# A change to a kernel

A Trainium2 kernel in raw Bass. Each change is traced through the code before it is run; then its result is given, and at the end why.

## The inputs

From the reference program:

~~~python
D_MODEL = 1024
BATCH = 1
SEQ = 256
DEPTH = 2
CHUNK = 64
N_A_LAYERS = DEPTH // 2
N_B_LAYERS = DEPTH - N_A_LAYERS
N_DENSE_LAYERS = (DEPTH + 1) // 2
N_MOE_LAYERS = DEPTH // 2
A_QK_DIM = 64
A_V_DIM = 2 * A_QK_DIM
A_HEADS = D_MODEL // (2 * A_QK_DIM)
A_QK_WIDTH = A_HEADS * 2 * A_QK_DIM
A_V_WIDTH = A_HEADS * A_V_DIM
B_HEAD_DIM = 64
B_Q_HEADS = D_MODEL // B_HEAD_DIM
B_KV_HEADS = 4
B_GROUP = B_Q_HEADS // B_KV_HEADS
WINDOW = 128
WINDOW_CHUNKS = WINDOW // CHUNK
BAND = WINDOW_CHUNKS * CHUNK
N_BUCKETS = 32
MAX_DISTANCE = 128
N_BIAS_HEADS = B_Q_HEADS
D_FF = 2816
N_EXPERTS = 8
TOP_K = 2
D_EXPERT = 3584
Q_BLOCK = 128
MOE_BLOCK = 256
ADA_SCALE = 0.5
EPS = 1e-6
NEG_INF = -1e30
kernel_name = "yoco_diffattn_swa_sink_moe_encoder"
_drawn_inputs = setup_inputs
def setup_inputs(seed: int = 0) -> dict:
    key = jax.random.key(seed)
    ks = iter(jax.random.split(key, 40))
    D = D_MODEL
    def w(shape, fan_in, scale=1.0):
        return jax.random.normal(next(ks), shape, jnp.float32) * (scale * fan_in ** -0.5)
    def gain(shape):
        return 1.0 + 0.05 * jax.random.normal(next(ks), shape, jnp.float32)
    def small(shape, s):
        return s * jax.random.normal(next(ks), shape, jnp.float32)
    return {
        "x": jax.random.normal(next(ks), (BATCH, SEQ, D), jnp.float32),
        "c": jax.random.normal(next(ks), (BATCH, D), jnp.float32),
        "ada_w": w((DEPTH, D, 6 * D), D, ADA_SCALE),
        "ada_b": small((DEPTH, 6 * D), 0.02),
        "norm_attn": gain((DEPTH, D)),
        "norm_ffn": gain((DEPTH, D)),
        "rel_bias": small((N_BUCKETS, N_BIAS_HEADS), 0.5),
        "a_w_qkv": w((N_A_LAYERS, D, 2 * A_QK_WIDTH + A_V_WIDTH), D),
        "a_q_norm": gain((N_A_LAYERS, A_QK_DIM)),
        "a_k_norm": gain((N_A_LAYERS, A_QK_DIM)),
        "a_lambda": small((N_A_LAYERS, 4, A_QK_DIM), 0.1),
        "a_subln": gain((N_A_LAYERS, A_V_DIM)),
        "a_w_o": w((N_A_LAYERS, A_V_WIDTH, D), A_V_WIDTH),
        "kv_ada_w": w((D, 2 * D), D, ADA_SCALE),
        "kv_ada_b": small((2 * D,), 0.02),
        "kv_norm": gain((D,)),
        "kv_w": w((D, 2 * B_KV_HEADS * B_HEAD_DIM), D),
        "kv_k_norm": gain((B_HEAD_DIM,)),
        "b_w_q": w((N_B_LAYERS, D, B_Q_HEADS * B_HEAD_DIM), D),
        "b_q_norm": gain((N_B_LAYERS, B_HEAD_DIM)),
        "b_sinks": small((N_B_LAYERS, B_Q_HEADS), 0.5),
        "b_w_o": w((N_B_LAYERS, B_Q_HEADS * B_HEAD_DIM, D), B_Q_HEADS * B_HEAD_DIM),
        "ffn_w_in": w((N_DENSE_LAYERS, D, 2 * D_FF), D),
        "ffn_w_out": w((N_DENSE_LAYERS, D_FF, D), D_FF),
        "moe_router_w": w((N_MOE_LAYERS, D, N_EXPERTS), D),
        "moe_router_b": small((N_MOE_LAYERS, N_EXPERTS), 0.01),
        "moe_w_in": w((N_MOE_LAYERS, N_EXPERTS, D, 2 * D_EXPERT), D),
        "moe_w_out": w((N_MOE_LAYERS, N_EXPERTS, D_EXPERT, D), D_EXPERT),
    }
def setup_inputs(seed=0):
    import zlib
    import numpy as np
    out = dict(_drawn_inputs(seed))
    spreads = {}
    factors = {'norm_attn': 3.619,
     'a_q_norm': 5.012,
     'a_k_norm': 6.124,
     'a_subln': 2.823,
     'kv_ada_b': 4.77,
     'kv_norm': 3.817,
     'kv_k_norm': 7.118,
     'b_q_norm': 8.0,
     'b_sinks': 8.0,
     'moe_router_b': 13.69}
    for name, (base, spread) in spreads.items():
        noise = np.random.default_rng([zlib.crc32(name.encode()), seed]).standard_normal(out[name].shape)
        drawn = base * np.exp(spread * noise) if base else spread * noise
        out[name] = __import__('jax').numpy.asarray(drawn.astype(out[name].dtype))
    for name, factor in factors.items():
        out[name] = (out[name] * factor).astype(out[name].dtype)
    return out
~~~

## The kernel

This version passes the check below. Parts that the changes do not touch are left out, as marked.

~~~python
import math
from contextlib import ExitStack
import concourse.bass as bass
import numpy as np
from concourse import mybir
ALU = mybir.AluOpType
ACT = mybir.ActivationFunctionType
AX = mybir.AxisListType.X
F32 = mybir.dt.float32
F32R = mybir.dt.float32r
I32 = mybir.dt.int32
P = 128
D = 1024
KT = D // P
TB = 2
# ... lines 16 to 24 left out
N_EXP = 8
D_EXP = 3584
EC = 512
E_STEPS = D_EXP // EC
# ... lines 29 to 42 left out
U_MOE = U_BO + KT
E_IN = KT
E_OUT = EC // P
E_UNITS = E_IN + E_OUT
MOE_STEPS = N_EXP * E_STEPS
U_END = U_MOE + MOE_STEPS * E_UNITS
MOD0 = (0, 1, 2, 3, 4, 6)
MOD1 = (0, 1, 2, 3, 4, 5)
# ... lines 51 to 55 left out
CST_IDENT, CST_TRI, CST_IOTA, CST_ONES, CST_LOWER = 0, 128, 256, 384, 512
CST_COLS = 512 + N_EXP * N_EXP
class Units:
    def __init__(self, first, turn=0, per_turn=0):
        assert per_turn % RAW_SLOTS == 0
        self.first, self.turn, self.per = first, turn, per_turn
    def raw(self, k):
        return (self.first + k) % RAW_SLOTS
    def split(self, k):
        return (self.first + k) % SPLIT_SLOTS
    def count(self, k):
        return self.turn * self.per + (self.first + k) if self.per else self.first + k
    def landed(self, k):
        n = 16 * ((self.first + k) // RAW_SLOTS + 1)
        return self.turn * (16 * self.per // RAW_SLOTS) + n if self.per else n
class Chain:
    def __init__(self, engine, sem):
        self.engine, self.sem, self.n, self.base = engine, sem, 0, None
    def __call__(self, instruction):
        instruction.then_inc(self.sem, 1)
        self.n += 1
        self.engine.wait_ge(self.sem, self.n if self.base is None else self.base + self.n)
def chunk_dynamic(turn):
    return not isinstance(turn, int)
def trunk(nc, t):
    ctx = ExitStack()
    with ctx:
        def sb(name, shape, dtype=F32):
            return ctx.enter_context(nc.sbuf_tensor(name, shape, dtype))
        def sem(name):
            return ctx.enter_context(nc.semaphore(name))
        WRAW = sb("WRAW", [P, RAW_SLOTS, UNIT])
        WHI = sb("WHI", [P, SPLIT_SLOTS, UNIT], F32R)
        WLO = sb("WLO", [P, SPLIT_SLOTS, UNIT], F32R)
        MOD = sb("MOD", [P, 9, D])
        SHR = sb("SHR", [P, 4 * D])
        X = sb("X", [P, TB, D])
        H = sb("H", [P, TB, D])
        HT_HI = sb("HT_HI", [P, KT, TB * P], F32R)
        HT_LO = sb("HT_LO", [P, KT, TB * P], F32R)
# ... lines 96 to 98 left out
        W4 = sb("W4", [P, D])
        S = sb("S", [P, 2, 2, 256])
        CST = sb("CST", [P, CST_COLS])
# ... lines 102 to 108 left out
        wr_lo = sb("wr_lo", [P, KT * N_EXP], F32R)
        rb = sb("rb", [P, N_EXP])
        ss = sb("ss", [P, TB, 16])
        nx = sb("nx", [P, TB, 2])
        sm = sb("sm", [P, S_BUFS, 16])
# ... lines 114 to 120 stand in the diff
        iota = CST[:, CST_IOTA:CST_IOTA + P]
        ones = CST[:, CST_ONES:CST_ONES + P]
        ADA = SHR[:, :].rearrange("p (s n) -> p s n", s=ADA_SLOTS)
# ... lines 124 to 140 left out
        KBT = MOD[:, 7, :].rearrange("p (j k) -> p j k", j=4)
        KV = MOD[:, 8, :].rearrange("p (i n) -> p i n", i=TB)
# ... lines 143 to 156 stand in the diff
            return ap.bitcast(F32)
        w_landed = [sem(f"w_landed{r}") for r in range(RAW_SLOTS)]
# ... lines 159 to 161 left out
        w_used = sem("w_used")
# ... lines 163 to 168 left out
        cst_landed = sem("cst_landed")
# ... lines 170 to 187 left out
        h_ready = sem("h_ready")
# ... lines 189 to 215 left out
        r_shift = sem("r_shift")
        r_exp = sem("r_exp")
# ... lines 218 to 226 stand in the diff
        xt_ready = sem("xt_ready")
# ... lines 228 to 236 stand in the diff
        x_v = t["x"].rearrange("b (i p) d -> p (b i) d", p=P)
        out_v = t["out"].rearrange("b (i p) d -> p (b i) d", p=P)
        ffin_v = t["ffn_w_in"].rearrange("l (u k p) (c f) -> (l u) p k c f", k=2, p=P, c=2)
        ein_v = t["moe_w_in"].rearrange("l e (k p) (c j f) -> (l e) j k p c f", p=P, c=2, j=E_STEPS)
# ... lines 241 to 250 stand in the diff
            with nc.allow_non_contiguous_dma(reason="short rows of c"):
                sp.dma_start(condT[:, :], t["c"].rearrange("b (p k) -> p (b k)", p=P)).then_inc(c_landed, 16)
            sp.wait_ge(mod_clear, 1)
            sp.dma_start(MOD[0:1, 0:2, :], t["ada_b"][0:1, 0:2 * D].rearrange("o (c n) -> o c n", c=2)
                         ).then_inc(modb_first, 16)
            sp.dma_start(X[:, :, :], x_v).then_inc(x_landed, 16)
            sp.dma_start(CST[:, :], t["cst"]).then_inc(cst_landed, 16)
            sp.wait_ge(ada_used, 2 * KT - 1)
            def load(u, k, src, first_round=False, dst_shape=None):
                if not first_round:
                    sp.wait_ge(w_lo, u.count(k - RAW_SLOTS) + 1)
                dst = WRAW[:, u.raw(k), :]
                if dst_shape is not None:
                    dst = dst.rearrange(*dst_shape[0], **dst_shape[1])
                sp.dma_start(dst, src).then_inc(w_landed[u.raw(k)], 16)
# ... lines 266 to 273 left out
            def ff_load_in(u, k0, s):
                for k in range(FF_IN):
                    sp.wait_ge(w_lo, u.count(k0 + k - RAW_SLOTS) + 1)
                    r = u.raw(k0 + k)
                    for kt, landed in enumerate((w_landed[r], w_landed_b[r])):
                        sp.dma_start(WRAW[:, r, kt * 512:kt * 512 + 512].rearrange("p (c f) -> p c f", c=2),
                                     ffin_v[k][:, kt, :, bass.ds(s * FC, FC)]).then_inc(landed, 16)
# ... lines 281 to 305 left out
            def moe_loads(p):
                base = U_MOE + p * MOE_STEPS * E_UNITS
                e_load_in(Units(base), 0, 0, 0)
                base += E_IN
                with sp.Fori(0, N_EXP - 1) as e:
# ... lines 311 to 316 left out
                    e_load_out(u, E_IN, e * E_STEPS + (E_STEPS - 1))
                e = N_EXP - 1
                with sp.Fori(0, E_STEPS - 1) as j:
                    u = Units(base, e * E_STEPS + j, E_UNITS)
# ... lines 321 to 337 stand in the diff
                for k in range(KT):
                    n = chunk * KT + k
                    if not (first and k < ADA_SLOTS):
                        pool.wait_ge(ada_used, turn * KT + (n - ADA_SLOTS + 1) if chunk_dynamic(turn)
# ... lines 342 to 345 left out
            for rows in (MOD[:, 2:5, :], MOD[:, 6, :]):
                pool.memset(rows, 0.0).then_inc(mod_cleared, 1)
# ... lines 348 to 350 left out
            pool.dma_start(MOD[0:1, 6, :], t["ada_b"][0:1, 5 * D:6 * D]).then_inc(modb_landed, 16)
            for c in range(1, ADA_EARLY):
                ada_load(c, t["ada_w"][0], c * D)
            for j in range(TOEP_SLOTS):
                pool.wait_ge(toep_dram[j], 16 * (NBIAS // TOEP_SLOTS + (j < NBIAS % TOEP_SLOTS)))
            pool.wait_ge(ada_used, ADA_EARLY * KT)
            bias_src = bass.AP(TOEP, P - 1, [[SPAN - 1, P], [P * SPAN, NBIAS], [1, 2 * P]])
            pool.dma_start(BIAS, bias_src).then_inc(bias_landed, 16)
            pool.wait_ge(bias_landed, 16)
            pool.memset(BIAS[0:64, :, 192:256], NEG).then_inc(bias_masked, 1)
            pool.wait_ge(attn["A"]["pt_psum"], TB * HEADS)
            pool.dma_start(GB, t["norm_ffn"][0:1, :].partition_broadcast(P)).then_inc(gain_landed, 16)
            pool.wait_ge(h_ready, 2 * TB)
            for rows in (MOD[:, 0:2, :], MOD[:, 5, :], MOD[:, 7:9, :]):
                pool.memset(rows, 0.0).then_inc(mod_cleared, 1)
            pool.wait_ge(h_ready, 3 * TB)
# ... lines 367 to 384 left out
            pool.memset(BIAS[0:64, :, 192:256], NEG).then_inc(bias_masked, 1)
            pool.memset(BIAS[0:64, :, 0:64], NEG).then_inc(bias_masked, 1)
# ... lines 387 to 406 stand in the diff
            def pair(b):
                return PS[:, b:b + 2, :].rearrange("p b n -> p (b n)")
            def hi(u, *units):
                for k in units:
                    act.wait_ge(w_landed[u.raw(k)], u.landed(k))
                    if u.first + k >= SPLIT_SLOTS:
                        act.wait_ge(w_used, u.count(k - SPLIT_SLOTS) + 1)
                    nc.scalar.activation(WHI[:, u.split(k), :], WRAW[:, u.raw(k), :], ACT.Copy
                                         ).then_inc(w_hi, 1)
            def hi_ff_in(u, units, turn, s0=False):
                first_step = [Units(U_FF).raw(k) for k in range(FF_IN)]
                for k in units:
                    r = u.raw(k)
                    act.wait_ge(w_landed_b[r], 16 if s0 else turn * 16 + (32 if r in first_step else 16))
# ... lines 421 to 437 left out
            def mod_rows(slot, bank, halves_before):
                act.wait_ge(mod_sum, halves_before + 2)
                nc.scalar.activation(MOD[:, slot, :], pair(bank), ACT.Copy).then_inc(mod_ready, 2)
            def ht_his(use, scale=None):
                for b in range(4):
                    act.wait_ge(ht_psum, 4 * use + b + 1)
                    nc.scalar.activation(
                        HT_HI[:, 2 * b:2 * b + 2, :].rearrange("p k s -> p (k s)"), PS[:, b, :], ACT.Copy,
                        **({} if scale is None else dict(scale=scale))).then_inc(ht_hi, 1)
            def transposed(first, dst_of, col, banks, total):
                for n, bank in enumerate(banks):
                    act.wait_ge(total, first + n + 1)
                    nc.scalar.activation(dst_of(n), PS[:, bank, :], ACT.Copy, scale=gcol[:, col:col + 1]
                                         ).then_inc(qkt_ready if total is qkt_psum else kbt_ready, 1)
# ... lines 452 to 495 left out
            small = [
# ... lines 497 to 567 left out
            def mod_half(slot, chunk, half):
                act.wait_ge(mod_sum, chunk * 2 + (2 * ADA_EARLY + 1 + half))
                row = MOD[:, bass.ds(slot, 1), half * 512:half * 512 + 512].rearrange("p o n -> p (o n)")
                nc.scalar.activation(row, PS[:, 3, :], ACT.Copy).then_inc(mod_ready, 1)
# ... lines 572 to 600 left out
            act.wait_ge(w_used, U_BQ)
# ... lines 602 to 609 left out
            act.wait_ge(w_used, U_BO)
# ... lines 611 to 616 left out
            nc.scalar.activation(wr_hi[:, :], wr[:, :], ACT.Copy).then_inc(wr_hi_ready, 1)
# ... lines 618 to 623 left out
            nc.scalar.activation(by_expert, PS[0:N_EXP, 4, 0:TB * P], ACT.Copy).then_inc(r_sbuf, 1)
            act.wait_ge(r_shift, 1)
            nc.scalar.activation(rt[:, 3, :], rt[:, 3, :], ACT.Exp).then_inc(r_exp, 1)
# ... lines 627 to 636 stand in the diff
                        act.wait_ge(w_used, last)
                    nc.scalar.activation(XT_HI.rearrange("p k s -> p (k s)"), pair(5), ACT.Copy
                                         ).then_inc(xt_hi, 1)
                def silu(u, k):
                    act.wait_ge(w_used, u.count(k) + 1)
                    nc.scalar.activation(ESIL, PS[:, 0, :], ACT.Silu).then_inc(e_silu, 1)
                def at(s):
                    act.wait_ge(e_at_psum, s + (steps0 + 1))
                    nc.scalar.activation(AT_HI[:, :], PS[:, 2, :], ACT.Copy).then_inc(e_at_hi, 1)
                def step(u, s):
                    hi(u, *range(0, 7))
# ... lines 648 to 656 stand in the diff
                base += E_IN
                silu(Units(base), -1)
                with act.Fori(0, N_EXP - 1) as e:
# ... lines 660 to 678 stand in the diff
        def _(dve):
            chain = Chain(dve, dve_chain)
            V_ = nc.vector
            def bc(ap, n):
                return ap.unsqueeze(2).broadcast_to([ap.shape[0], ap.shape[1], n])
            def lo(u, *units):
                for k in units:
                    dve.wait_ge(w_hi, u.count(k) + 1)
                    V_.tensor_tensor(WLO[:, u.split(k), :], WRAW[:, u.raw(k), :],
                                     f32(WHI[:, u.split(k), :]), ALU.subtract).then_inc(w_lo, 1)
            def products(n0, row, ks):
                for k in ks:
# ... lines 691 to 693 left out
                    V_.scalar_tensor_tensor(row, ADA[:, k % ADA_SLOTS, :], condT[:, k:k + 1], row,
                                            ALU.mult, ALU.add).then_inc(ada_used, 1)
# ... lines 696 to 705 left out
            def fold(scale_slot, scale, gains):
# ... lines 707 to 710 left out
                V_.scalar_tensor_tensor(MOD[:, scale_slot, :], scale, 1.0, GB,
                                        ALU.add, ALU.mult).then_inc(gain_used, 1)
            def norm(scale_slot, shift, gains):
                dve.wait_ge(gain_used, gains)
                for i in range(TB):
                    chain(V_.scalar_tensor_tensor(H[:, i, :], X[:, i, :], nx[:, i, 1:2], MOD[:, scale_slot, :],
                                                  ALU.mult, ALU.mult))
                    V_.tensor_tensor(H[:, i, :], H[:, i, :], shift, ALU.add
                                     ).then_inc(h_ready, 1)
            def ht_los(use, scale=None):
                for b in range(4):
                    dve.wait_ge(ht_hi, 4 * use + b + 1)
                    dst = HT_LO[:, 2 * b:2 * b + 2, :].rearrange("p k s -> p (k s)")
                    high = f32(HT_HI[:, 2 * b:2 * b + 2, :].rearrange("p k s -> p (k s)"))
                    if scale is None:
                        V_.tensor_tensor(dst, PS[:, b, :], high, ALU.subtract).then_inc(ht_lo, 1)
# ... lines 727 to 729 left out
            def head_norm(count, heads, width, src_of, dst_of, done, squares_wide=None):
                for i in range(TB):
                    dve.wait_ge(sq_ready, count + i + 1)
                    chain(V_.tensor_reduce(ss[:, i, 0:heads],
                                           W4[:, 0:heads * width].rearrange("p (h d) -> p h d", h=heads),
                                           axis=AX, op=ALU.add))
# ... lines 736 to 789 left out
            def pair(b):
                return PS[:, b:b + 2, :].rearrange("p b n -> p (b n)")
# ... lines 792 to 894 left out
            dve.wait_ge(w_used, U_KV)
# ... lines 896 to 918 left out
            dve.wait_ge(w_used, U_MOE)
# ... lines 920 to 922 left out
            norm(MOD1[4], MOD[:, MOD1[3], :], 5)
            ht_los(6)
            lo(u, 20, 21)
            def tok_e(n):
# ... lines 927 to 933 stand in the diff
            shape4 = [P, TB, N_EXP, N_EXP]
            above = W4[:, 0:128].rearrange("p (i e f) -> p i e f", i=TB, e=N_EXP)
            equal = W4[:, 128:256].rearrange("p (i e f) -> p i e f", i=TB, e=N_EXP)
            other, own = logits.unsqueeze(2).broadcast_to(shape4), logits.unsqueeze(3).broadcast_to(shape4)
            lower = CST[:, CST_LOWER:].rearrange("p (e f) -> p e f", e=N_EXP).unsqueeze(1).broadcast_to(shape4)
# ... lines 939 to 945 left out
            V_.tensor_tensor(ex, logits, bc(small[:, 0:2], N_EXP), ALU.subtract).then_inc(r_shift, 1)
# ... lines 947 to 951 left out
            chain(V_.tensor_tensor(wt, ex, bc(small[:, 4:6], N_EXP), ALU.mult))
            dve.wait_ge(pos_psum, 1)
            chain(V_.tensor_copy(rt[:, 5, :], PS[:, 6, 0:16]))
            chain(V_.tensor_reduce(small[0:1, 6:7], PS[0:1, 6, 16:24], axis=AX, op=ALU.max))
            V_.tensor_scalar(flag[:, :], small[0:1, 6:7], float(P), None, ALU.is_gt).then_inc(flag_ready, 1)
            def moe(p):
                steps0 = MOE_STEPS * p
                if p:
                    chain(V_.tensor_scalar(rt[:, 5, :], rt[:, 5, :], -float(P), None, ALU.add))
                for e in range(N_EXP):
# ... lines 962 to 972 stand in the diff
                                     f32(XT_HI.rearrange("p k s -> p (k s)")), ALU.subtract).then_inc(xt_ready, 1)
                def act(s):
                    dve.wait_ge(e_silu, s + (steps0 + 1))
                    V_.tensor_tensor(EACT, ESIL, PS[:, 1, :], ALU.mult).then_inc(e_act, 1)
# ... lines 977 to 1028 stand in the diff
                return nc.tensor.matmul(out, a, b, start=start, stop=stop)
            def split_mm(out, a_hi, a_lo, w_hi_ap, w_lo_ap, start, stop):
                mm(out, a_hi, w_hi_ap, start, False)
                mm(out, a_hi, w_lo_ap, False, False)
                return mm(out, a_lo, w_hi_ap, False, stop)
            def split_ready(u, k):
                pe.wait_ge(w_lo, u.count(k) + 1)
            def project(u, k0, bank):
                for k in range(KT):
                    split_ready(u, k0 + k)
                    s = u.split(k0 + k)
                    for i in range(TB):
                        rows = slice(i * P, i * P + P)
# ... lines 1042 to 1045 left out
                    last.then_inc(w_used, 1)
            def ht_transposes(src, ready, counts):
                for i in range(TB):
                    pe.wait_ge(ready, counts[i])
                    for k in range(KT):
                        at = (k % 2) * 256 + i * P
# ... lines 1052 to 1062 left out
            def attention(a):
                sems = attn[a]
                def logits(n):
# ... lines 1066 to 1068 left out
                    for m in range(2):
                        rows = slice(m * 64, m * 64 + 64)
# ... lines 1071 to 1076 left out
                def transposes(n):
# ... lines 1078 to 1081 left out
                    for m in range(1 if a == "A" else 2):
                        for kt in range(i + 1):
                            at = m * 256 + kt * P
# ... lines 1085 to 1152 left out
            def f_in(u, k0, ks, first, last):
                for k in ks:
                    split_ready(u, k0 + k)
                    s = u.split(k0 + k)
                    for kt in range(2):
                        cols, kk = slice(kt * 512, kt * 512 + 512), 2 * k + kt
                        for i in range(TB):
                            rows = slice(i * P, i * P + P)
# ... lines 1161 to 1170 left out
            def f_out(u, k0, c, start, stop):
                split_ready(u, k0)
                s = u.split(k0)
                for i in range(TB):
                    rows = slice(c * 256 + i * P, c * 256 + i * P + P)
# ... lines 1176 to 1181 left out
            def mod_half(slot, chunk, half):
# ... lines 1183 to 1185 left out
                row = MOD[:, bass.ds(slot, 1), half * 512:half * 512 + 512].rearrange("p o n -> p (o n)")
# ... lines 1187 to 1221 left out
            for k in range(KT // 2):
                split_ready(u, k)
                s = u.split(k)
                for kt in range(2):
                    cols, kk = slice(kt * 512, kt * 512 + 512), 2 * k + kt
                    for i in range(TB):
                        rows = slice(i * P, i * P + P)
                        last = split_mm(PS[:, 4 + i, :], HT_HI[:, kk, rows], HT_LO[:, kk, rows], WHI[:, s, cols],
                                        WLO[:, s, cols], kk == 0, kk == KT - 1)
                last.then_inc(w_used, 1)
# ... lines 1232 to 1235 left out
            for b in range(2):
                for j in (2 * b, 2 * b + 1):
                    for i in range(TB):
                        at = (j % 2) * 256 + i * P
# ... lines 1240 to 1264 left out
            m0, m1 = rt[:, 2, 0:N_EXP], rt[:, 2, N_EXP:2 * N_EXP]
            mm(PS[:, 6, 0:8], tri, m0)
            mm(PS[:, 6, 8:16], ones, m0, True, False)
            mm(PS[:, 6, 8:16], tri, m1, False, True)
            mm(PS[:, 6, 16:24], ones, m0, True, False)
# ... lines 1270 to 1285 stand in the diff
                        split_ready(u, k)
                        s = u.split(k)
# ... lines 1288 to 1296 left out
                        last.then_inc(w_used, 1)
# ... lines 1298 to 1302 left out
                def e_out(u, k0, s, start, stop):
                    pe.wait_ge(e_at, s + (steps0 + 1))
                    for c in range(4):
                        split_ready(u, k0 + c)
                        slot, rows = u.split(k0 + c), slice(c * P, (c + 1) * P)
                        for half in range(2):
                            cols = slice(half * 512, half * 512 + 512)
                            last = split_mm(PS[:, 3 + half, :], AT_HI[:, rows], AT_LO[:, rows],
# ... lines 1311 to 1349 stand in the diff
                    expert(e)
# ... lines 1351 to 1365 stand in the diff
        "a_lambda", "a_subln", "a_w_o", "kv_ada_w", "kv_ada_b", "kv_norm", "kv_w", "kv_k_norm", "b_w_q",
        "b_q_norm", "b_sinks", "b_w_o", "ffn_w_in", "ffn_w_out", "moe_router_w", "moe_router_b", "moe_w_in",
# ... lines 1368 to 1403 left out
~~~

## The check

Each version is built for the chip and then run in the instruction-level simulator with its race detector on. The run must end, and the outputs must be finite and agree with the reference within bounds. A version can fail by a data race, a semaphore race, a deadlock, NaN or inf, wrong values, a read of memory that it has not written, or a refusal by the build. The simulator fills memory that was never written with NaN and refuses most reads of bytes that still belong to an earlier tile. The race detector takes semaphore waits and drains, with what follows from them, as order. Queue order serves between TensorE's matmuls and transposes, except in the row-tile case below; on another engine it does not order a compute instruction's write after an earlier compute instruction's read, whatever the distance. It also counts as data races, when nothing orders them, two engines on one PSUM bank and 32-partition quadrant, reads included; two matmuls from different row tiles of one tiling mode into one bank and quadrant; and two Pool instructions in which different Q7 cores both read or both write the same 16 partitions, the cores being counted from each operand's start partition. A wait on an engine's compute instruction covers its earlier compute instructions. Most reads of SBUF or PSUM bytes last written under another tensor's name are refused, padding included.

## Change 1, to the kernel above

~~~diff
--- before.py
+++ after.py
@@ -114,7 +114,14 @@
         neglam = sb("neglam", [P, 4])
         rt = sb("rt", [P, 8, TB * N_EXP])
         flag = sb("flag", [1, 1], I32)
+        tokid = sb("tokid", [P, TB])
+        slot_tok = sb("slot_tok", [P, N_EXP], I32)
+        tok_row = sb("tok_row", [P, TB * 2], I32)
+        tok_w = sb("tok_w", [P, TB * 2])
+        pick = sb("pick", [P, 3, TB * N_EXP])
         PS = ctx.enter_context(nc.psum_tensor("PS", [P, 8, 512], F32))
+        H_ROWS = nc.dram_tensor("h_rows", (TB * P, D), F32)
+        Y_ROWS = nc.dram_tensor("y_rows", (N_EXP * TB * P, D), F32)
         TOEP = nc.dram_tensor("toep_rows", (NBIAS, P, SPAN), F32)
         ident = CST[:, CST_IDENT:CST_IDENT + P]
         tri = CST[:, CST_TRI:CST_TRI + P]
@@ -143,14 +150,11 @@
         KDUP = MOD[:, 6, :].rearrange("p (i j c d) -> p i j c d", i=TB, j=4, c=2)
         SEL = SHR[:, 0:2048].rearrange("p (e i s) -> p e i s", e=N_EXP, i=TB)
         by_expert = W4[0:N_EXP, 512:512 + TB * P]
-        XACC = MOD[:, 0:2, :]
         Y = MOD[:, 2, :]
         EACT = MOD[:, 3, 0:512]
         ESIL = MOD[:, 4, 0:512]
-        SELT_CUR = MOD[:, 6, 0:256]
-        OUT = MOD[:, 7:9, :]
-        SELW = OUT.rearrange("p a (e i s) -> p (a e) i s", i=TB, s=P)
-        SELW_CUR = MOD[:, 6, 256:512]
+        XG = MOD[:, 6, :]
+        PICKED = ((MOD[:, 0, :], MOD[:, 1, :]), (MOD[:, 7, :], MOD[:, 8, :]))
         XT_HI = HT_HI[:, 0:4, :].rearrange("p a (b s) -> p (a b) s", b=2)
         XT_LO = HT_LO[:, 0:4, :].rearrange("p a (b s) -> p (a b) s", b=2)
         def f32(ap):
@@ -218,9 +222,13 @@
         mask_ready = sem("mask_ready")
         pos_psum = sem("pos_psum")
         flag_ready = sem("flag_ready")
-        selw_ready = sem("selw_ready")
-        selw_cur = sem("selw_cur")
-        selt_psum = sem("selt_psum")
+        h_stored = sem("h_stored")
+        slots_psum = sem("slots_psum")
+        slots_ready = sem("slots_ready")
+        rows_ready = sem("rows_ready")
+        xg_landed = sem("xg_landed")
+        y_stored = sem("y_stored")
+        picked = [sem(f"picked{i}") for i in range(TB)]
         sel_ready = sem("sel_ready")
         g_psum = sem("g_psum")
         xt_hi = sem("xt_hi")
@@ -228,9 +236,6 @@
         e_silu, e_act = sem("e_silu"), sem("e_act")
         e_at_psum, e_at_hi, e_at = sem("e_at_psum"), sem("e_at_hi"), sem("e_at")
         ey_ready = sem("ey_ready")
-        selt_cur = sem("selt_cur")
-        sc_psum = sem("sc_psum")
-        sc_added = sem("sc_added")
         out_ready, out_stored = sem("out_ready"), sem("out_stored")
         dve_chain = sem("dve_chain")
         x_squares = sem("x_squares")
@@ -241,10 +246,9 @@
         eout_v = t["moe_w_out"].rearrange("l e (s p) d -> (l e s) p d", p=P)
         kvw_v = t["kv_w"].rearrange("(u k p) n -> u p k n", k=2, p=P)
         SMALL = 13
-        def overflow(engine):
+        def overflow_flag(engine):
             engine.wait_ge(flag_ready, 1)
-            over = engine.value_load(flag[0:1, 0:1], min_val=0, max_val=1)
-            return engine.If(over > 0)
+            return engine.value_load(flag[0:1, 0:1], min_val=0, max_val=1)
         block = ctx.enter_context(nc.Block())
         @block.sync
         def _(sp):
@@ -321,17 +325,15 @@
                     e_load_in(u, 0, e, j + 1)
                     e_load_out(u, E_IN, e * E_STEPS + j)
                 e_load_out(Units(base + (MOE_STEPS - 1) * E_UNITS), 0, MOE_STEPS - 1)
-            def store(p):
-                for b in range(TB):
-                    sp.wait_ge(out_ready, TB * p + b + 1)
-                    sp.dma_start(out_v[:, b, :], OUT[:, b, :]).then_inc(out_stored, 16)
-                sp.wait_ge(out_stored, 32 * (p + 1))
             moe_loads(0)
-            store(0)
-            with overflow(sp):
+            over = overflow_flag(sp)
+            with sp.If(over > 0):
                 moe_loads(1)
-                store(1)
                 sp.nop()
+            for b in range(TB):
+                sp.wait_ge(out_ready, b + 1)
+                sp.dma_start(out_v[:, b, :], PICKED[b][1]).then_inc(out_stored, 16)
+            sp.wait_ge(out_stored, 16 * TB)
         @block.gpsimd
         def _(pool):
             def ada_load(chunk, w, col, first=False, turn=0):
@@ -387,20 +389,33 @@
             pool.memset(BIAS[64:128, :, 0:128], NEG).then_inc(bias_masked, 1)
             pool.wait_ge(attn["B"]["pt_psum"], TB * HEADS)
             pool.dma_start(GB, t["norm_ffn"][1:2, :].partition_broadcast(P)).then_inc(gain_landed, 16)
-            def scatter_matrices(p):
-                pool.wait_ge(selw_ready, TB * N_EXP * p + TB)
-                if p:
-                    pool.wait_ge(selt_psum, N_EXP)
-                pool.tensor_copy(SELW_CUR, SELW[:, 0, :, :].rearrange("p i s -> p (i s)")).then_inc(selw_cur, 1)
-                with pool.Fori(1, N_EXP) as e:
-                    pool.wait_ge(selw_ready, e * TB + (TB * N_EXP * p + TB))
-                    pool.wait_ge(selt_psum, e + N_EXP * p)
-                    pool.tensor_copy(SELW_CUR, SELW[:, bass.ds(e, 1), :, :].rearrange("p o i s -> p (o i s)")
-                                     ).then_inc(selw_cur, 1)
-            scatter_matrices(0)
-            with overflow(pool):
-                scatter_matrices(1)
+            def gathered(dst, rows, index, landed):
+                pool.indirect_dma_start(dst, None, rows.ap(), bass.IndirectOffsetOnAxis(ap=index, axis=0)
+                                        ).then_inc(landed, 16)
+            def moe(p):
+                pool.wait_ge(slots_ready, p + 1)
+                gathered(XG, H_ROWS, slot_tok[:, 1:2], xg_landed)
+                for e in range(N_EXP):
+                    if e + 2 < N_EXP:
+                        pool.wait_ge(g_psum, N_EXP * p + e + 2)
+                        gathered(XG, H_ROWS, slot_tok[:, e + 2:e + 3], xg_landed)
+                    pool.wait_ge(ey_ready, N_EXP * p + e + 2)
+                    row = (e * TB + p) * P
+                    pool.dma_start(Y_ROWS.ap()[row:row + P, :], Y).then_inc(y_stored, 16)
+                    pool.wait_ge(y_stored, 16 * (N_EXP * p + e + 1))
+            for i in range(TB):
+                pool.wait_ge(h_ready, 5 * TB + i + 1)
+                pool.dma_start(H_ROWS.ap()[i * P:(i + 1) * P, :], H[:, i, :]).then_inc(h_stored, 16)
+            over = overflow_flag(pool)
+            pool.wait_ge(h_stored, 16 * TB)
+            moe(0)
+            with pool.If(over > 0):
+                moe(1)
                 pool.nop()
+            pool.wait_ge(rows_ready, 1)
+            for i in range(TB):
+                for k in range(2):
+                    gathered(PICKED[i][k], Y_ROWS, tok_row[:, 2 * i + k:2 * i + k + 1], picked[i])
         @block.scalar
         def _(act):
             chain = Chain(act, x_squares)
@@ -627,10 +642,6 @@
             load_table(ACT.Silu)
             def moe(p):
                 steps0 = MOE_STEPS * p
-                def selt(e):
-                    act.wait_ge(selt_psum, e + (N_EXP * p + 1))
-                    act.wait_ge(sc_added, e * 4 + (4 * N_EXP * p + 1))
-                    nc.scalar.activation(SELT_CUR, PS[:, 7, 0:TB * P], ACT.Copy).then_inc(selt_cur, 1)
                 def xt(e, last=None):
                     act.wait_ge(g_psum, e + (N_EXP * p + 1))
                     if not isinstance(e, int):
@@ -648,9 +659,6 @@
                     at(s - 1)
                     hi(u, *range(7, 12))
                     silu(u, 7)
-                def y(e, last):
-                    act.wait_ge(w_used, last)
-                    nc.scalar.activation(Y, pair(3), ACT.Copy).then_inc(ey_ready, 1)
                 base = U_MOE + p * MOE_STEPS * E_UNITS
                 xt(0)
                 hi(Units(base), *range(0 if p else 6, 8))
@@ -660,19 +668,16 @@
                     with act.Fori(0, E_STEPS - 1) as j:
                         step(Units(base, e * E_STEPS + j, E_UNITS), e * E_STEPS + j + 1)
                     u = Units(base, e * E_STEPS + (E_STEPS - 1), E_UNITS)
-                    selt(e)
                     xt(e + 1, u.count(-E_OUT))
                     step(u, e * E_STEPS + E_STEPS)
-                    y(e, u.count(E_UNITS))
                 e = N_EXP - 1
                 with act.Fori(0, E_STEPS - 1) as j:
                     step(Units(base, e * E_STEPS + j, E_UNITS), j + (e * E_STEPS + 1))
-                selt(e)
                 at(MOE_STEPS - 1)
                 hi(Units(base + (MOE_STEPS - 1) * E_UNITS), *range(0, 4))
-                y(e, base + (MOE_STEPS - 1) * E_UNITS + E_OUT)
+            over = overflow_flag(act)
             moe(0)
-            with overflow(act):
+            with act.If(over > 0):
                 moe(1)
                 act.nop()
         @block.vector
@@ -927,7 +932,9 @@
                 return rt[:, n, :].rearrange("p (i e) -> p i e", i=TB)
             logits, rank, mask, ex, wt, pos = (tok_e(n) for n in range(6))
             small = rt[:, 6, :]
-            V_.memset(XACC, 0.0).then_inc(sc_added, 1)
+            chain(V_.tensor_tensor(W4[:, 256:384], ident, iota, ALU.mult))
+            chain(V_.tensor_reduce(tokid[:, 0:1], W4[:, 256:384], axis=AX, op=ALU.add))
+            V_.tensor_scalar(tokid[:, 1:2], tokid[:, 0:1], float(P), None, ALU.add).then_inc(ey_ready, 1)
             dve.wait_ge(r_logits, 1)
             chain(V_.tensor_tensor(logits, PS[:, 5, 0:16].rearrange("p (i e) -> p i e", i=TB),
                                    rb[:, :].unsqueeze(1).broadcast_to([P, TB, N_EXP]), ALU.add))
@@ -962,11 +969,38 @@
                     for i in range(TB):
                         V_.tensor_scalar(SEL[:, e, i, :], iota, pos[:, i, e:e + 1], mask[:, i, e:e + 1],
                                          ALU.is_equal, ALU.mult).then_inc(sel_ready, 1)
-                def selw(*experts):
-                    for e in experts:
+                def rows():
+                    rank2, wt2, pos2 = rt[:, 1, :], rt[:, 4, :], rt[:, 5, :]
+                    at, chosen, part = pick[:, 0, :], pick[:, 1, :], pick[:, 2, :]
+                    at3 = at.rearrange("p (i e) -> p i e", i=TB)
+                    part3 = part.rearrange("p (i e) -> p i e", i=TB)
+                    first_row = iota[:, 0:N_EXP].unsqueeze(1).broadcast_to([P, TB, N_EXP])
+                    chain(V_.scalar_tensor_tensor(at3, first_row, float(TB * P), pos, ALU.mult, ALU.add))
+                    for k in range(2):
+                        chain(V_.tensor_scalar(chosen, rank2, float(k), None, ALU.is_equal))
+                        chain(V_.tensor_tensor(part, chosen, at, ALU.mult))
+                        chain(V_.tensor_reduce(small[:, 8 + 2 * k:10 + 2 * k], part3, axis=AX, op=ALU.add))
+                        chain(V_.tensor_tensor(part, chosen, wt2, ALU.mult))
+                        chain(V_.tensor_reduce(small[:, 12 + 2 * k:14 + 2 * k], part3, axis=AX, op=ALU.add))
                         for i in range(TB):
-                            V_.tensor_scalar(SELW[:, e, i, :], iota, pos[:, i, e:e + 1], wt[:, i, e:e + 1],
-                                             ALU.is_equal, ALU.mult).then_inc(selw_ready, 1)
+                            chain(V_.tensor_copy(tok_w[:, 2 * i + k:2 * i + k + 1],
+                                                 small[:, 12 + 2 * k + i:13 + 2 * k + i]))
+                    for k in range(2):
+                        for i in range(TB):
+                            last = V_.tensor_copy(tok_row[:, 2 * i + k:2 * i + k + 1],
+                                                  small[:, 8 + 2 * k + i:9 + 2 * k + i])
+                            if k and i:
+                                last.then_inc(rows_ready, 1)
+                            else:
+                                chain(last)
+                def slots():
+                    dve.wait_ge(slots_psum, p + 1)
+                    V_.tensor_copy(slot_tok[:, :], PS[:, 7, 0:N_EXP]).then_inc(slots_ready, 1)
+                def y(e, last):
+                    dve.wait_ge(w_used, last)
+                    if not isinstance(e, int) or e or p:
+                        dve.wait_ge(y_stored, e * 16 + 16 * N_EXP * p)
+                    V_.tensor_tensor(Y, pair(3), MOD[:, MOD1[5], :], ALU.mult).then_inc(ey_ready, 1)
                 def xt(e):
                     dve.wait_ge(xt_hi, e + (N_EXP * p + 1))
                     V_.tensor_tensor(XT_LO.rearrange("p k s -> p (k s)"), pair(5),
@@ -977,52 +1011,56 @@
                 def at_lo(s):
                     dve.wait_ge(e_at_hi, s + (steps0 + 1))
                     V_.tensor_tensor(AT_LO[:, :], PS[:, 2, :], f32(AT_HI[:, :]), ALU.subtract).then_inc(e_at, 1)
-                def step(u, s):
-                    lo(u, *range(0, 7))
+                def step(u, s, before=None):
+                    if before is not None:
+                        lo(u, *range(0, 5))
+                        y(before, u.count(0))
+                        lo(u, 5, 6)
+                    else:
+                        lo(u, *range(0, 7))
                     at_lo(s - 1)
                     lo(u, *range(7, 12))
                     act(s)
-                def scattered(e):
-                    for n in range(4):
-                        i, half = n // 2, n % 2
-                        dve.wait_ge(sc_psum, e * 4 + (4 * N_EXP * p + n + 1))
-                        dve.wait_ge(sc_added, e * 4 + (4 * N_EXP * p + n + 1))
-                        row = XACC[:, i, half * 512:half * 512 + 512]
-                        V_.tensor_tensor(row, row, PS[:, (7, 3, 4, 7)[n], :], ALU.add).then_inc(sc_added, 1)
+                def steps(e, before=None):
+                    turn = e * E_STEPS
+                    step(Units(base, turn, E_UNITS) if not isinstance(e, int) else Units(base + turn * E_UNITS),
+                         turn + 1, before)
+                    with dve.Fori(1, E_STEPS - 1) as j:
+                        step(Units(base, turn + j, E_UNITS), j + (turn + 1))
+                def turn_over(e):
+                    xt(e + 1)
+                    last = e * E_STEPS + (E_STEPS - 1)
+                    step(Units(base, last, E_UNITS) if not isinstance(e, int) else Units(base + last * E_UNITS),
+                         last + 1)
                 base = U_MOE + p * MOE_STEPS * E_UNITS
                 xt(0)
-                if p:
-                    dve.wait_ge(out_stored, 32)
-                selw(0, 1)
-                lo(Units(base), *range(0 if p else 6, 7))
-                selw(2, 3)
-                lo(Units(base), 7)
-                selw(4, 5)
+                slots()
+                lo(Units(base), *range(0 if p else 6, 8))
                 base += E_IN
                 act(0)
-                selw(6, 7)
-                with dve.Fori(0, N_EXP - 1) as e:
-                    with dve.Fori(0, E_STEPS - 1) as j:
-                        step(Units(base, e * E_STEPS + j, E_UNITS), e * E_STEPS + j + 1)
-                    xt(e + 1)
-                    step(Units(base, e * E_STEPS + (E_STEPS - 1), E_UNITS), e * E_STEPS + E_STEPS)
-                    scattered(e)
+                if not p:
+                    rows()
+                steps(0)
+                turn_over(0)
+                with dve.Fori(1, N_EXP - 1) as e:
+                    steps(e, e - 1)
+                    turn_over(e)
                 e = N_EXP - 1
-                with dve.Fori(0, E_STEPS - 1) as j:
-                    step(Units(base, e * E_STEPS + j, E_UNITS), j + (e * E_STEPS + 1))
+                steps(e, e - 1)
                 at_lo(MOE_STEPS - 1)
                 lo(Units(base + (MOE_STEPS - 1) * E_UNITS), *range(0, 4))
-                scattered(e)
-                dve.wait_ge(sc_added, 4 * N_EXP * (p + 1) + 1)
-                if p:
-                    dve.wait_ge(out_stored, 32)
-                for i in range(TB):
-                    chain(V_.tensor_tensor(OUT[:, i, :], XACC[:, i, :], MOD[:, MOD1[5], :], ALU.mult))
-                    V_.tensor_tensor(OUT[:, i, :], OUT[:, i, :], X[:, i, :], ALU.add).then_inc(out_ready, 1)
+                y(e, base + (MOE_STEPS - 1) * E_UNITS + E_OUT)
+            over = overflow_flag(dve)
             moe(0)
-            with overflow(dve):
+            with dve.If(over > 0):
                 moe(1)
                 dve.nop()
+            for i in range(TB):
+                dve.wait_ge(picked[i], 32)
+                chain(V_.scalar_tensor_tensor(PICKED[i][0], PICKED[i][0], tok_w[:, 2 * i:2 * i + 1], X[:, i, :],
+                                              ALU.mult, ALU.add))
+                V_.scalar_tensor_tensor(PICKED[i][1], PICKED[i][1], tok_w[:, 2 * i + 1:2 * i + 2], PICKED[i][0],
+                                        ALU.mult, ALU.add).then_inc(out_ready, 1)
         @block.tensor
         def _(pe):
             def mm(out, a, b, start=True, stop=True):
@@ -1270,16 +1308,24 @@
             mm(PS[:, 6, 16:24], ones, m1, False, True).then_inc(pos_psum, 1)
             def moe(p):
                 steps0 = MOE_STEPS * p
-                if p:
-                    pe.wait_ge(sc_added, 4 * N_EXP + 1)
                 pe.wait_ge(sel_ready, TB * N_EXP * p + TB)
-                def gather(e):
+                def gather_first():
                     for k in range(KT):
                         out = PS[:, 5 + k // 4, (k % 4) * P:(k % 4) * P + P]
                         for i in range(TB):
-                            sel = SEL[:, e, i, :] if isinstance(e, int) else SEL[
-                                :, bass.ds(e, 1), i, :].rearrange("p o s -> p (o s)")
-                            last = mm(out, H[:, i, k * P:(k + 1) * P], sel, i == 0, i == 1)
+                            last = mm(out, H[:, i, k * P:(k + 1) * P], SEL[:, 0, i, :], i == 0, i == 1)
+                    last.then_inc(g_psum, 1)
+                def slots():
+                    pe.wait_ge(sel_ready, TB * N_EXP * (p + 1))
+                    for e in range(N_EXP):
+                        for i in range(TB):
+                            last = mm(PS[:, 7, e:e + 1], SEL[:, e, i, :], tokid[:, i:i + 1], i == 0, i == 1)
+                    last.then_inc(slots_psum, 1)
+                def gather(e):
+                    pe.wait_ge(xg_landed, e * 16 + 16 * (N_EXP - 1) * p)
+                    for k in range(KT):
+                        last = nc.tensor.transpose(PS[:, 5 + k // 4, (k % 4) * P:(k % 4) * P + P],
+                                                   XG[:, k * P:(k + 1) * P], ident)
                     last.then_inc(g_psum, 1)
                 def e_in(u, ks):
                     for k in ks:
@@ -1311,39 +1357,26 @@
                                             WHI[:, slot, cols], WLO[:, slot, cols],
                                             start and c == 0, stop and c == 3)
                         last.then_inc(w_used, 1)
-                def step(u, s, start, stop):
+                def step(u, s, start, stop, e=None):
                     pe.wait_ge(e_act, s + steps0)
                     e_in(u, range(0, 4))
                     e_transposes(s - 1)
                     e_in(u, range(4, 8))
+                    if start:
+                        pe.wait_ge(ey_ready, e + (N_EXP * p + 1))
                     e_out(u, 8, s - 1, start, stop)
-                def scatter(e):
-                    pe.wait_ge(ey_ready, e + (N_EXP * p + 1))
-                    pe.wait_ge(selt_cur, e + (N_EXP * p + 1))
-                    for n in range(4):
-                        i, half = n // 2, n % 2
-                        if n == 3:
-                            pe.wait_ge(sc_added, e * 4 + (4 * N_EXP * p + 2))
-                        mm(PS[:, (7, 3, 4, 7)[n], :], SELT_CUR[:, i * P:(i + 1) * P],
-                           Y[:, half * 512:half * 512 + 512]).then_inc(sc_psum, 1)
                 base = U_MOE + p * MOE_STEPS * E_UNITS
-                gather(0)
+                gather_first()
+                slots()
                 pe.wait_ge(xt_ready, N_EXP * p + 1)
                 e_in(Units(base), range(0, 8))
                 base += E_IN
-                pe.wait_ge(sel_ready, TB * N_EXP * (p + 1))
                 def expert(e):
                     if not (isinstance(e, int) and e == N_EXP - 1):
                         gather(e + 1)
                     turn = e * E_STEPS
                     u = Units(base, turn, E_UNITS) if not isinstance(e, int) else Units(base + turn * E_UNITS)
-                    pe.wait_ge(sc_added, e * 4 + (4 * N_EXP * p + 1))
-                    pe.wait_ge(selw_cur, e + (N_EXP * p + 1))
-                    for i in range(TB):
-                        last = nc.tensor.transpose(PS[:, 7, i * P:(i + 1) * P], SELW_CUR[:, i * P:(i + 1) * P],
-                                                   ident)
-                    last.then_inc(selt_psum, 1)
-                    step(u, turn + 1, True, False)
+                    step(u, turn + 1, True, False, e)
                     with pe.Fori(1, E_STEPS - 1) as j:
                         step(Units(base, turn + j, E_UNITS), j + (turn + 1), False, False)
                 with pe.Fori(0, N_EXP - 1) as e:
@@ -1351,15 +1384,14 @@
                     pe.wait_ge(xt_ready, e + (N_EXP * p + 2))
                     u = Units(base, e * E_STEPS + (E_STEPS - 1), E_UNITS)
                     step(u, e * E_STEPS + E_STEPS, False, True)
-                    scatter(e)
                 e = N_EXP - 1
                 expert(e)
                 u = Units(base + (MOE_STEPS - 1) * E_UNITS)
                 e_transposes(MOE_STEPS - 1)
                 e_out(u, 0, MOE_STEPS - 1, False, True)
-                scatter(e)
+            over = overflow_flag(pe)
             moe(0)
-            with overflow(pe):
+            with pe.If(over > 0):
                 moe(1)
                 pe.nop()
 _INS = ["x", "c", "ada_w", "ada_b", "norm_attn", "norm_ffn", "rel_bias", "a_w_qkv", "a_q_norm", "a_k_norm",
~~~

### Trace

1. Hunks in diff order.
 - Allocations: new `tokid`, `slot_tok`, `tok_row`, `tok_w`, `pick` (a few hundred bytes per partition), DRAM `H_ROWS` and `Y_ROWS`.
 - Views: `XACC`, `OUT`, `SELW*`, `SELT_CUR` go; `XG` = MOD slot 6, `PICKED` = MOD slots 0, 1, 7, 8.
 - Semaphores: the `selw`, `selt` and `sc` families go; `h_stored`, `slots_*`, `rows_ready`, `xg_landed`, `y_stored`, `picked` come.
 - `overflow` becomes `overflow_flag`, with the `If` written at each engine.
 - SP: the output store moves after the `If`.
 - Pool: stores H, gathers XG, stores Y, gathers PICKED.
 - ACT: loses `selt` and `y`.
 - DVE: `tokid`, `rows`, `slots`, `y`, reordered steps, and a final combine after the `If`.
 - PE: `gather_first`, `slots`, transposing `gather`; `scatter` removed.

2. `tokid`: `ident*iota` reduced over the row gives p, then p+128 for the second block. Both intermediate writes go through `chain`; the last increments `ey_ready` to 1. PE reads it in `slots()` after `sel_ready` 16, which DVE raises later, so the write is covered. W4 columns 256:384 lie outside `above`, `equal` and `by_expert` (512:768). Earlier W4 users sit in omitted lines.

3. PE `slots()`: eight two-matmul groups in bank 7, one column each. Does one group's `first_mm` clear another's bits in mid-group? The groups run one after another, each closed before the next opens; the Trainium skill says clearing affects bits and not data, so finished columns survive. Empty slots give token 0, a valid row. DVE converts to int32 in `slot_tok` and raises `slots_ready`. In pass 1, DVE's SEL rewrite follows its own wait `slots_psum` 1, which covers both PE reads of SEL. Closed.

4. XG traffic. Pool issues slots 1, then e+2 for e = 0..5: seven per pass. PE `gather(1)` waits 16, `gather(4)` waits 64, `gather(7)` waits 112; pass 1 adds `16 * (N_EXP - 1)` = 112. Can two gathers on one semaphore be in flight? Gather e+2 follows `g_psum` 8p+e+2, which PE `gather(e+1)` raises after its own landing wait. One is in flight at a time. XG is overwritten only after those transposes. Pass 1's first gather follows `slots_ready` 2, behind `g_psum` 9. Closed by the `g_psum` wait.

5. H store: `pool.wait_ge(h_ready, 5 * TB + i + 1)`, so 11 and 12. `norm` adds TB per call, and the last call passes gains 5, giving 10 if there are five norms and nothing else. Do other increments exist? `ht_los(6)` marks a seventh use of HT, so two further HT uses by attention exist, and `ht_transposes(src, ready, counts)` takes its semaphore as a parameter. One of the two counting into `h_ready` gives exactly 12. The lines that would decide are left out, so this is not settled and carries no finding.

6. Y and banks 3, 4. `y(e)` raises `ey_ready` to e+2. PE's starting `e_out` waits e+8p+1: 1 for e=0 (from `tokid`), 4 for e=3, 9 for pass 1 e=0, which is `y(7)`. So evacuation precedes overwriting. `y(before, u.count(0))` waits for all units before turn 7e, hence the last `e_out` of expert e-1. The Y rewrite waits `y_stored` 16e (plus 128 in pass 1); Pool's e-th store has reached that. VectorE reads only `pair(3)` from PSUM; MOD slot 5 is SBUF. Closed.

7. Is there a circular wait at an expert boundary? At expert e PE does `gather(e+1)`, then `e_in` units 0..7, then waits `ey_ready`. DVE does lo 0..4, y(e-1), lo 5, 6, and y needs only earlier `w_used`. Pool waits `ey_ready` e+2 after already issuing XG e+2, which PE needs next. No cycle.

8. `rows()`: `at` = 256*e + pos; `Y_ROWS` row is `(e * TB + p) * P` + slot = 256e + 128p + slot, matching both passes, since `rows` runs before pass 1 subtracts 128. `small` columns 8..15 fit 16. Every dependent step is chained and the last copy raises `rows_ready`. Pool's earlier `y_stored` waits complete the Y rows before the indirect reads. Closed.

9. `picked[i]` takes two DMAs, and DVE waits 32, the full count for both. MOD slots 0, 1, 7, 8 belong to attention-side work finished before the MoE. SP's `out_ready` 1 and 2 are raised once, outside the `If`; that count does not depend on the branch.

10. Which counters do depend on the branch? `Chain` keeps a Python count: `self.n += 1`, then `wait_ge(self.sem, self.n ...)`. In `moe(1)`, traced inside `with dve.If(over > 0)`, the line `if p: chain(V_.tensor_scalar(rt[:, 5, :], rt[:, 5, :], -float(P), ...))` adds 1 to n at build time and 1 to `dve_chain` only if the branch runs. `rows()` is under `if not p`, and the new `y`, `slots`, `xt`, `step` do not chain.

11. Take N as the chain value after `moe(0)`. Building `moe(1)` makes n = N+1. After the `If`, new code runs `chain(V_.scalar_tensor_tensor(PICKED[i][0], ...))`: n = N+2 and a wait for N+2. With the branch skipped, `dve_chain` went N to N+1. The wait is never met: no other instruction can raise it, since the next chain is behind this wait in DVE's queue. Does `base` rescue it? It is an added constant, and no printed line between the `If` and the loop resets `base` or `n`. The former code chained nothing after the `If`; its final OUT chains were inside `moe(p)`.

12. Is the branch skipped on these inputs? `flag` is set when some expert has more than 128 of 256 tokens. 512 assignments over 8 experts average 64. The adaLN shift is common to all tokens and moves logits by a few tenths; `moe_router_b` times 13.69 has spread about 0.14; token logits spread near 1. Doubling one expert's load past 128 is possible but unlikely. If it did happen, both counts would agree and the combine would proceed.

13. After the stall, `out_ready` never reaches 1, so SP waits for ever at `sp.wait_ge(out_ready, b + 1)`. The other engines reach their ends.

14. Weighing: steps 2 to 9 show orders that hold, with the `h_ready` count unconfirmed. Step 11 is certain whenever no expert overflows. The forecast is a hang of DVE at the first chained combine after the skipped `If`, unless the inputs overflow an expert.

Verdict before the run: it deadlocks (chance of passing: 14 in 100).

### Result

The version deadlocked.

~~~text
DeadlockException: Deadlock detected!
simulate(): machine quiescent with 8 timeline(s) still parked — deadlock:
  Core 0: DVE waits for an instruction of its own.
  The program has branches, so an instruction said to be still to come may never run.
  Core 0: DVE is stuck at I-5561 (TensorScalarPtr, kernel.py:1062): dve_chain (Sem231) is 198 and must be >= 199. DVE I-5563 (TensorScalarPtr, kernel.py:1060) would add 1, but comes 1 instruction after this wait, on the same engine.
  Core 0: PE is stuck at I-9271 (EventSemaphore, just after kernel.py:1067): barrier_Pool_Activation_PE_DVE_SP_release (Sem97) is 0 and must be >= 1. PL I-9278 (EventSemaphore) would add 4, but comes 1 instruction after I-9277, where PL is stuck.
  Core 0: PL is stuck at I-9277 (EventSemaphore, just after kernel.py:393): barrier_Pool_Activation_PE_DVE_SP_gather (Sem96) is 2 and must be >= 4. SP I-9274 (Drain, just after kernel.py:335) would add 1, but comes 3 instructions after I-1109, where SP is stuck; 1 more instruction would add to it.
  Core 0: ACT is stuck at I-9269 (EventSemaphore, just after kernel.py:429): barrier_Pool_Activation_PE_DVE_SP_release (Sem97) is 0 and must be >= 1. PL I-9278 (EventSemaphore) would add 4, but comes 1 instruction after I-9277, where PL is stuck.
  Core 0: SP is stuck at I-1109 (DMACopy, kernel.py:335): out_ready (Sem229) is 0 and must be >= 1. DVE I-5561 (TensorScalarPtr, kernel.py:1062) would add
~~~

## Trying a fix

Step 11 found this: `dve_chain` is 198, but line 1062 waits for 199, the skipped branch's `-float(P)` link being counted at build time. The message is cut after SP's `out_ready`. A repair can keep the branch's increment off `dve_chain` yet still order that subtraction.

~~~diff
--- before.py
+++ after.py
@@ -227,4 +227,5 @@
         slots_ready = sem("slots_ready")
         rows_ready = sem("rows_ready")
+        pos_shifted = sem("pos_shifted")
         xg_landed = sem("xg_landed")
         y_stored = sem("y_stored")
@@ -965,5 +966,6 @@
                 steps0 = MOE_STEPS * p
                 if p:
-                    chain(V_.tensor_scalar(rt[:, 5, :], rt[:, 5, :], -float(P), None, ALU.add))
+                    V_.tensor_scalar(rt[:, 5, :], rt[:, 5, :], -float(P), None, ALU.add).then_inc(pos_shifted, 1)
+                    dve.wait_ge(pos_shifted, 1)
                 for e in range(N_EXP):
                     for i in range(TB):
~~~

No printed `chain` call then remains inside DVE's branch, so the build count equals the semaphore on both paths, and the first combine waits for 198. The branch keeps its read-after-write wait through `pos_shifted`. One more semaphore should fit, with `dve_chain` at Sem231 and the 256 on the core, of which some are reserved. The remaining risk is a race or wrong values in the combine or the output store, which the stall hid; the printed waits there look complete. Chance of passing: 83 in 100.

The patched version passed the check.

The run confirms the cause: with the subtraction off `dve_chain`, the combine and the output store finish with agreeing values. It was a run in the simulator, not on a chip. The patch cures the fault and gives up no overlap, since `pos_shifted` keeps the same wait in the branch. These inputs skip the branch, so pass 1 stays untested. A separate semaphore for the final combine would also serve.

## Why change 1 failed

A counter kept by Python at build time must agree with its semaphore on every path that reaches a later wait. The rule comes from the code: `Chain` adds to `self.n` while the kernel is built, and the chip adds only when the instruction runs.

The former kernel had the same chained subtraction, but its later chains stood inside `moe(p)` and none followed the `If`. The change put the first such chain after it.

A chip would hang too: the debugging page of the Trainium skill lists unsatisfiable semaphore waits as a cause.

The trace in hindsight. The forecast of the trace was right, and step 11 decided it: N is 197.

Step 7 is false in "y needs only earlier `w_used`": `y` also waits `y_stored`, 16(e-1) for expert e-1 in pass 0. The store it needs waits for `ey_ready` e, reached one expert earlier, so no cycle arises.

Step 8's "complete the Y rows" is too wide: with the branch skipped, only rows with p = 0 are stored. The patched version passed with the others never written, so the gathers of `PICKED` were not refused for them.

Step 5 rested on left-out lines; Pool stopped only at the end barrier, so its waits for `h_ready` 11 and 12 were met. Step 9's claim on the MOD slots also rested on left-out lines, and the passing run reported no race there. Step 12's estimate is settled: the branch was skipped.

To carry over. When an instruction counted by a build-time semaphore counter sits in a runtime branch, check every wait that uses that counter after the branch, on the skipped path too. Placing a chained instruction after such a branch, where none stood before, is enough to expose the mismatch.
